# A change to a kernel

A Trainium2 kernel in raw Bass. Each change is traced through the code before it is run; then its result is given, and at the end why.

## The inputs

From the reference program:

~~~python
D_MODEL = 1024
BATCH = 1
SEQ = 1024
DEPTH = 1
N_HEADS = 8
HEAD_DIM = 64
N_KV_HEADS = 2
GROUP = N_HEADS // N_KV_HEADS
ATTN_WIDTH = N_HEADS * HEAD_DIM
KV_WIDTH = 2 * N_KV_HEADS * HEAD_DIM
N_NSA_BRANCHES = 3
CMP_BLOCK = 32
CMP_STRIDE = 16
CMP_HIDDEN = 64
SEL_BLOCK = 64
SEL_TOP_N = 16
WINDOW = 512
Q_BLOCK = 128
POOL_GROUPS = 4
POOL_GROUP_DIM = 128
POOL_WIDTH = POOL_GROUPS * POOL_GROUP_DIM
POOL_WINDOWS = (2, 4, 8, 16)
N_MIXERS = 2
D_FF = 4 * D_MODEL
IN_WIDTH = ATTN_WIDTH + N_NSA_BRANCHES * KV_WIDTH + N_NSA_BRANCHES * N_HEADS + POOL_WIDTH + N_MIXERS * D_MODEL
EPS = 1e-6
NEG = -1e30
FORCE = 1e6
kernel_name = "nsa_pool_gated_hybrid"
_drawn_inputs = setup_inputs
def setup_inputs(seed: int = 0) -> dict:
    key = jax.random.key(seed)
    ks = jax.random.split(key, 16)
    def nrm(k, shape, fan_in):
        return jax.random.normal(k, shape, jnp.float32) * (fan_in ** -0.5)
    def gain(k, shape):
        return 1.0 + 0.02 * jax.random.normal(k, shape, jnp.float32)
    return {
        "x": jax.random.normal(ks[0], (BATCH, SEQ, D_MODEL), jnp.float32),
        "norm1_g": gain(ks[1], (DEPTH, D_MODEL)),
        "w_in": nrm(ks[2], (DEPTH, D_MODEL, IN_WIDTH), D_MODEL),
        "cmp_pe": 0.02 * jax.random.normal(ks[3], (DEPTH, 2, CMP_BLOCK, HEAD_DIM), jnp.float32),
        "cmp_w1": nrm(ks[4], (DEPTH, 2, CMP_BLOCK, HEAD_DIM, CMP_HIDDEN), CMP_BLOCK * HEAD_DIM),
        "cmp_w2": nrm(ks[5], (DEPTH, 2, CMP_HIDDEN, HEAD_DIM), CMP_HIDDEN),
        "w_attn_proj": nrm(ks[6], (DEPTH, ATTN_WIDTH, D_MODEL), ATTN_WIDTH),
        "w_pool": nrm(ks[7], (DEPTH, POOL_GROUPS, POOL_GROUP_DIM, POOL_GROUP_DIM), POOL_GROUP_DIM),
        "pool_scale": gain(ks[8], (DEPTH, POOL_WIDTH)),
        "w_pool_proj": nrm(ks[9], (DEPTH, POOL_WIDTH, D_MODEL), POOL_WIDTH),
        "w_out": nrm(ks[10], (DEPTH, D_MODEL, D_MODEL), D_MODEL),
        "norm2_g": gain(ks[11], (DEPTH, D_MODEL)),
        "w_ff1": nrm(ks[12], (DEPTH, D_MODEL, D_FF), D_MODEL),
        "w_ff2": nrm(ks[13], (DEPTH, D_FF, D_MODEL), D_FF),
        "final_g": gain(ks[14], (D_MODEL,)),
    }
def setup_inputs(seed=0):
    import zlib
    import numpy as np
    out = dict(_drawn_inputs(seed))
    spreads = {}
    factors = {'norm1_g': 4.742,
     'cmp_pe': 200.0,
     'pool_scale': 18.338,
     'norm2_g': 13.312,
     'final_g': 23.653}
    for name, (base, spread) in spreads.items():
        noise = np.random.default_rng([zlib.crc32(name.encode()), seed]).standard_normal(out[name].shape)
        drawn = base * np.exp(spread * noise) if base else spread * noise
        out[name] = __import__('jax').numpy.asarray(drawn.astype(out[name].dtype))
    for name, factor in factors.items():
        out[name] = (out[name] * factor).astype(out[name].dtype)
    return out
~~~

## The kernel

This version passes the check below. Parts that the changes do not touch are left out, as marked.

~~~python
import concourse.bass as bass
from concourse import mybir
from contextlib import ExitStack
def hybrid_trunk(nc, x, norm1_g, w_in, cmp_pe, cmp_w1, cmp_w2, w_attn_proj, w_pool, pool_scale,
                 w_pool_proj, w_out, norm2_g, w_ff1, w_ff2, final_g, out):
    f32 = mybir.dt.float32
    f32r = mybir.dt.float32r
    ALU = mybir.AluOpType
    ACT = mybir.ActivationFunctionType
    P = 128
    S, D = x.shape[1], x.shape[2]
    KT = D // P
    TT = S // P
    HALF = 512
    FF = w_ff1.shape[2]
    HEADS, HD, GROUPS = 8, 64, 2
    GR = HEADS // GROUPS
    WIN_TILES = 512 // P
    NCMP, CSTRIDE, CBLOCK = 63, 16, 32
    CP = 64
    NEG = -1e30
    EPS = 1e-6
    O_GATE = HEADS * HD + 3 * 2 * GROUPS * HD
# ... lines 24 to 27 left out
    U_POOL, U_GATE, U_KC, U_VC, U_KS, U_VS, U_KW, U_VW, U_Q = 0, 4, 5, 6, 7, 8, 9, 10, 11
    N1 = 15
    NZ = N1
# ... lines 31 to 35 left out
    N_MISC = 19
# ... lines 37 to 44 left out
    with ctx:
        def sem(name):
            return ctx.enter_context(nc.semaphore(name))
        START = (nc.sbuf_base + 63) // 64 * 64
        END = nc.sbuf_usable_end
        cursor = [START]
# ... lines 51 to 55 left out
        def place(name, shape, dt=f32):
            off = cursor[0]
            cursor[0] += size_of(shape)
            assert cursor[0] <= END, (name, cursor[0] - END)
            return nc.alloc_sbuf_tensor_at(name, shape, dt, offset=off)
# ... lines 61 to 65 left out
        ident = place("ident", [P, P])
        ones = place("ones", [P, P])
        gcol = place("gcol", [P, 2 * KT + 4])
        g1, g2, psc = gcol[:, 0:KT], gcol[:, KT:2 * KT], gcol[:, 2 * KT:]
        qscale = place("qscale", [P, N1])
        ssum = place("ssum", [P, TT])
        msq = place("msq", [P, TT])
        rms = place("rms", [P, TT])
        rstd = place("rstd", [P, TT])
        gates = place("gates", [P, TT, HEADS, 3])
        cvalid = place("cvalid", [P, 1])
        mx = place("mx", [P, 2, GR, 3])
        nb = place("nb", [P, 2, GR, 3])
        esum = place("esum", [P, 2, GR, 3])
        rs = place("rs", [P, 2, GR, 3])
        ARENA = cursor[0]
        kS = place("kS", [P, GROUPS, S], f32r)
        kW = place("kW", [P, GROUPS, S], f32r)
# ... lines 84 to 90 stand in the diff
        REGION = cursor[0]
        ORDER = [7, 1, 6, 2, 5, 3, 4, 0]
        ITER = [(g, i) for g in range(GROUPS) for i in ORDER]
        NIT = len(ITER)
        def n_slc(i):
            return (i + 1) * P
        def n_win(i):
            return min(i + 1, WIN_TILES + 1) * P
        def n_row(i):
            return n_slc(i) + n_win(i) + CP
# ... lines 101 to 115 stand in the diff
        xt = place("xt", [P, TT, D])
        after_x = cursor[0]
        cw1 = place("cw1", [P, 2, CBLOCK // 2, HD])
# ... lines 119 to 125 stand in the diff
        cursor[0] = REGION
        up = place("up", [P, 4, PAD + S])
        tA = place("tA", [P, PAD + S])
        tB = place("tB", [P, PAD + S])
        icnt = place("icnt", [P, 4, PAD])
# ... lines 131 to 137 stand in the diff
        gtd = place("gtd", [NG, S])
        pe2 = place("pe2", [P, 2, CBLOCK // 2])
        cb = place("cb", [HD, 2])
        cu = place("cu", [HD, 2, P])
        cv = place("cv", [HD, P])
        cz = place("cz", [HD, P])
        kcs = place("kcs", [P, P])
        cursor[0] = ARENA
        yhi = place("yhi", [P, 4, S], f32r)
        ohi = place("ohi", [P, 4, S], f32r)
        olo = place("olo", [P, 4, S], f32r)
        ylo = place("ylo", [P, 4, S], f32r)
        RAW = cursor[0]
        xT = place("xT", [P, KT, S])
        TAIL = cursor[0]
        xr = place("xr", [P, 2, D])
        mg = place("mg", [P, 2, 2, HALF])
        mt = place("mt", [P, 2, HALF])
        ct = place("ct", [P, 2, HALF])
        cursor[0] = QUERIES - size_of([P, 2, S])
        oraw = [None, place("oraw1", [P, 2, S])]
        oraw[0] = place("oraw0", [P, 2, S])
        assert RAW <= QUERIES - size_of([P, 2, S]) and cursor[0] <= TAIL
        cursor[0] = ARENA
        h2hi = place("h2hi", [P, KT, S], f32r)
        h2lo = place("h2lo", [P, KT, S], f32r)
        assert cursor[0] == RAW
        cursor[0] = TAIL
# ... lines 166 to 171 left out
        cursor[0] = ARENA
# ... lines 173 to 179 left out
        proj = nc.dram_tensor("proj_scratch", [N1 * P, S], f32).ap()
# ... lines 181 to 192 left out
        st_proj = [sem("st_proj0"), sem("st_proj1")]
# ... lines 194 to 198 left out
        misc, misc_ev = sem("misc"), sem("misc_ev")
        k_hi, v_hi, gate_tanh = sem("k_hi"), sem("v_hi"), sem("gate_tanh")
        gelu_arg, gelu_tanh = sem("gelu_arg"), sem("gelu_tanh")
        k_ready = sem("k_ready")
        q_in = [sem("q_in0"), sem("q_in1")]
        q_hi, q_lo = sem("q_hi"), sem("q_lo")
        s_slc, s_win, m_slc, m_win = sem("s_slc"), sem("s_win"), sem("m_slc"), sem("m_win")
# ... lines 206 to 225 left out
        def proj_col(n):
            return O_POOL + P * n if n < U_GATE else O_GATE if n == U_GATE else O_GATE - 6 * P + P * (n - U_KC) if n < U_Q \
                else P * (n - U_Q)
        first_block = [0]
        for g, i in ITER:
            first_block.append(first_block[-1] + len(blocks(i)))
        BLOCK_SHARE = (0, 4, 8, 12, 16)
# ... lines 233 to 235 left out
        def chunk(it, r):
            b = blocks(ITER[it][1])
            lo, hi = [round(len(b) * c / 16) for c in BLOCK_SHARE[r:r + 2]]
            return [(first_block[it] + k, k, *b[k]) for k in range(lo, hi)]
        Z_STEPS = 2 * KT - 2
        def branch_cols(i):
            a, b = n_slc(i), n_slc(i) + n_win(i)
            return (0, a), (a, b), (b, b + CP)
# ... lines 244 to 253 left out
        def _(sp):
            def load(n, src, slot):
                sp.wait_ge(w_hi, n - 1)
                sp.wait_ge(w_lo, n - 1)
                sp.dma_start(wraw[:, slot], src).then_inc(w_raw[slot], 16)
            for lo, src in ((0, norm1_g), (KT, norm2_g), (2 * KT, pool_scale)):
                rows = src[0].rearrange("(k p) -> k p", p=P)
                sp.dma_start(grow[lo:lo + rows.shape[0]], rows).then_inc(const_in, 16)
# ... lines 262 to 271 left out
            def load_unit(n):
                if n < N1:
# ... lines 274 to 276 left out
                    load(n, w_in_u[:, :, bass.ds(O_MERGE + (q % 2) * D + (q // 2) * P, P)], n % 2)
                else:
                    load_ab(n, n % 2, n - N3)
            def load_parts(n, slot, low, high):
                sp.wait_ge(w_hi, n - 1)
                sp.wait_ge(w_lo, n - 1)
                sp.dma_start(wraw[:, slot, 0:4], low).then_inc(w_raw[slot], 16)
                sp.dma_start(wraw[:, slot, 4:8], high).then_inc(w_raw[slot], 16)
            def load_ab(n, slot, m):
                load_parts(n, slot, w_ap_u[:, :, bass.ds(P * m, P)], w_pp_u[:, :, bass.ds(P * m, P)])
            def rows(unit):
                sp.wait_ge(st_proj[unit % 2], 16 * (unit // 2 + 1))
                return proj[unit * P:(unit + 1) * P, :]
            def load_shifted(dst, unit, s):
                src = rows(unit).rearrange("(g d) t -> d g t", d=HD)
                sp.dma_start(dst[0:HD], src).then_inc(s, 16)
                sp.dma_start(dst[HD:P, :, 0:S - 1], src[:, :, 1:S]).then_inc(s, 16)
            def load_twice(dst, unit, s):
# ... lines 295 to 300 stand in the diff
                sp.wait_ge(ev[0], n + 1)
                sp.wait_ge(ev[1], n + 1)
                sp.dma_start(proj[n * P:(n + 1) * P, :], stage[:, n % 2]).then_inc(st_proj[n % 2], 16)
                if n == U_GATE:
                    for unit in range(4):
                        src = rows(unit)
                    sp.wait_ge(pad_ready, 1)
                    sp.dma_start(up[:, :, PAD:], proj[0:4 * P, :].rearrange("(k p) t -> p k t", p=P)).then_inc(u_in, 16)
                    sp.dma_start(wp[:], w_pool[0].rearrange("g c d -> c g d")).then_inc(pool_w_in, 16)
                if n == U_KC:
                    sp.dma_start(gtd[:], rows(U_GATE)[0:NG]).then_inc(gate_in, 16)
                if n == U_VC:
                    load_shifted(ldA, U_KC, kc_in)
                if n == U_KS:
                    load_shifted(ldB, U_VC, vc_in)
                if n == 9:
                    sp.wait_ge(misc, 3)
                    sp.dma_start(ldA[:, 0], rows(U_VS)).then_inc(vs_in, 16)
                if n == 10:
                    sp.wait_ge(misc, 5)
                    load_twice(ldB, U_KS, ks_in)
                if n == 11:
                    sp.dma_start(ldA[:, 1], rows(U_VW)).then_inc(vw_in, 16)
# ... lines 324 to 338 stand in the diff
            def store_o(it):
                g, i = ITER[it]
                sp.wait_ge(o_ready, it + 1)
                dst = oscr[g * GR * HD:(g + 1) * GR * HD, i * P:(i + 1) * P].rearrange("(r d) t -> d r t", d=HD)
# ... lines 343 to 351 stand in the diff
                if 1 <= it <= Z_STEPS:
                    store_z(it, 1)
                if it >= 1:
                    store_o(it - 1)
                if it + 2 < NIT:
                    load_q(it + 2)
                if it < Z_STEPS:
                    load_unit(NZ + it + 4)
                    store_z(it + 1, 0)
            def load_o(g):
                for s in range(2):
                    sp.wait_ge(st_o[s], 16 * (NIT // GROUPS // 2) * (g + 1))
                sp.dma_start(oraw[g][:], oscr[g * 2 * P:(g + 1) * 2 * P, :].rearrange("(k p) t -> p k t", p=P)).then_inc(o_in[g], 16)
            zscr_m = zscr.rearrange("(m z p) t -> m p z t", z=2, p=P)
            def load_gates(m, peeled):
                for h in range(2):
                    if not peeled:
# ... lines 369 to 371 left out
            def load_x(t, peeled, slot):
                if not peeled:
                    sp.wait_ge(xr_t, t - 1)
                sp.dma_start(xr[:, slot], x[0, bass.ds(P * t, P), :]).then_inc(xr_in[slot], 16)
            sp.wait_ge(s_win, GR * NIT)
# ... lines 377 to 420 left out
        def _(pool):
# ... lines 422 to 431 left out
            for j in range(4):
                for side in range(2):
                    last = pool.memset(qscale[side * HD:(side + 1) * HD, U_Q + j:U_Q + j + 1],
                                       2.0 ** (2 * j + side + 1) * HD ** -0.5)
            last.then_inc(consts, 1)
            def h_low(t):
                pool.wait_ge(h_hi, t + 1)
                nc.gpsimd.tensor_tensor(alo[:, :, t * P:(t + 1) * P], hraw[:, t % 2],
                                        ahi[:, :, t * P:(t + 1) * P].bitcast(f32), ALU.subtract).then_inc(h_lo, 1)
# ... lines 441 to 446 left out
            link(pool.iota(TC[:], pattern=[[-P, TT], [CSTRIDE, CP]], base=CBLOCK - 1, channel_multiplier=-1,
# ... lines 448 to 452 left out
            link(pool.affine_select(out=TC[:], in_=TC[:], compare_op=ALU.is_ge, fill=NEG, base=-(CBLOCK - 1),
                                    pattern=[[P, TT], [-CSTRIDE, CP]], channel_multiplier=1))
            link(pool.affine_select(out=TW[:, 0:P], in_=TW[:, 0:P], compare_op=ALU.is_gt, fill=NEG, base=0,
                                    pattern=[[1, P]], channel_multiplier=-1))
            link(pool.memset(TC[:, :, NCMP:CP], NEG))
# ... lines 458 to 468 left out
            pool.memset(chid[:, :, :, NCMP:CP], 0.0).then_inc(consts, 1)
# ... lines 470 to 483 left out
        def _(act):
            def split_hi(n, slot, raw_count, first=False):
                act.wait_ge(w_raw[slot], raw_count)
                if not first:
                    act.wait_ge(u_done, 2 * (n - 1))
                nc.scalar.activation(whi[:, slot], wraw[:, slot], ACT.Copy).then_inc(w_hi, 1)
# ... lines 490 to 492 left out
            def h_high(t):
                act.wait_ge(hraw_ready, t + 1)
                nc.scalar.activation(ahi[:, :, t * P:(t + 1) * P], hraw[:, t % 2], ACT.Copy).then_inc(h_hi, 1)
# ... lines 496 to 509 left out
            def evac_proj(n, slot, col, reuse=None):
                act.wait_ge(u_done, 2 * n + 1)
                if reuse is not None:
                    act.wait_ge(st_proj[slot], reuse)
                nc.scalar.activation(stage[:, slot, 0:HALF], psU[:, 2 * slot], ACT.Copy, scale=qscale[:, col]).then_inc(ev[0], 1)
            act.wait_ge(consts, 1)
            act.wait_ge(h_lo, TT)
            step = [0]
            def wait_misc(s):
                assert s == step[0] + 1, (s, step)
                step[0] = s
                act.wait_ge(misc, s)
            def gelu_tanh_of(b):
                act.wait_ge(gelu_arg, b + 1)
                nc.scalar.activation(cz[:, 0:GROUPS * NCMP], cv[:, 0:GROUPS * NCMP], ACT.Tanh, scale=GELU_C).then_inc(gelu_tanh, 1)
            def value_hi(s, vt, q):
                act.wait_ge(misc, s)
                ps = psX[:, (s - 1) % 4].rearrange("p (t g d) -> p t g d", t=4, g=GROUPS)
                nc.scalar.activation(vt[:, 4 * q:4 * q + 4, :, 0:HD], ps, ACT.Copy).then_inc(v_hi, 1)
# ... lines 529 to 536 stand in the diff
                if n == 9:
                    gelu_tanh_of(1)
                if n == 11:
                    value_hi(15, vS, 0)
                    value_hi(16, vS, 1)
                    key_hi(kS, ldB, ks_in)
                if n == 12:
                    act.wait_ge(misc, 17)
                    nc.scalar.activation(gate_t[:], psX[:, 16 % 4, 0:TT * NG], ACT.Tanh, scale=0.5).then_inc(gate_tanh, 1)
                    value_hi(18, vW, 0)
# ... lines 547 to 557 stand in the diff
                if k == 0:
                    act.wait_ge(nb_ready, it * GR + r + 1)
                nc.scalar.activation(PB[it % 2][:, r, lo:hi], PB[it % 2][:, r, lo:hi], ACT.Exp,
                                     scale=2.0 ** -(g * GR + r + 1), bias=nb[:, it % 2, r, k:k + 1],
                                     accum_out=esum[:, it % 2, r, k:k + 1]).then_inc(exp_done, 1)
            def prob_hi(B, kind):
                rows = CP if kind == "cmp" else P
                act.wait_ge(t_done, B + 1)
                if B >= 2:
                    act.wait_ge(pv_done, B - 1)
                nc.scalar.activation(pth[0:rows, B % 2], psX[0:rows, B % 2], ACT.Copy).then_inc(pt_hi, 1)
            def out_half(it):
                act.wait_ge(pv_done, first_block[it + 1])
                if it >= 1:
                    act.wait_ge(o_ready, it)
                nc.scalar.activation(otmp[:], psX[HD:P, 2], ACT.Copy).then_inc(o_half, 1)
            def gate_hi(q, h):
                act.wait_ge(u_done, 2 * (NZ + q) + h + 1)
                if q:
# ... lines 577 to 589 stand in the diff
                        gate_hi(it, 1)
                    if r == 0 and it < Z_STEPS:
                        split_hi(NZ + it + 2, (NZ + it) % 2, raw_need(NZ + it + 2))
                    if r == 2 and it < Z_STEPS:
                        gate_hi(it + 1, 0)
                    if r == 2 and it + 2 < NIT:
                        query_hi(it + 2)
                    todo = chunk(it, r)
                    for k in range(max(len(todo), 3)):
                        if k < len(todo):
                            prob_hi(todo[k][0], todo[k][2])
                        if k < 3 and it + 1 < NIT:
                            exponentials(it + 1, r, k)
                out_half(it)
            def part_hi(dst, src):
                nc.scalar.activation(dst, src, ACT.Copy).then_inc(yo_hi, 1)
            split_hi(N3, N3 % 2, raw_need(N3))
            for h in range(2):
                part_hi(yhi[:, :, h * HALF:(h + 1) * HALF], yraw[:, :, h * HALF:(h + 1) * HALF])
            gate_hi(2 * KT - 1, 0)
# ... lines 610 to 614 left out
            gate_hi(2 * KT - 1, 1)
            act.wait_ge(yo_lo, 5)
            def mixed(n, slot, m, t_slot, need, tile):
                split_hi(n + 1, (slot + 1) % 2, need)
                act.wait_ge(xr_t, m + 1)
                nc.scalar.activation(xT[:, 0:4, bass.ds(P * m, P)],
                                     psX[:, 2 * t_slot].rearrange("p (k t) -> p k t", k=4), ACT.Copy).then_inc(xT_a, 1)
                for h in range(2):
                    act.wait_ge(c_sum, 2 * m + h + 1)
                    nc.scalar.activation(ahi[:, bass.ds(m, 1), h * HALF:(h + 1) * HALF], ct[:, h:h + 1], ACT.Copy,
# ... lines 625 to 629 left out
            def out_evac(m):
                for h in range(2):
                    act.wait_ge(res[h], m + 1)
                    nc.scalar.activation(h2hi[:, bass.ds(m, 1), h * HALF:(h + 1) * HALF], xT[:, bass.ds(m, 1), h * HALF:(h + 1) * HALF],
                                         ACT.Copy, scale=g2[:, bass.ds(m, 1)]).then_inc(h2_hi, 1)
# ... lines 635 to 639 left out
            def up_evac(n, u, s, t):
# ... lines 641 to 643 left out
                for h in range(2):
                    act.wait_ge(rsq_ready, s + h + 1)
                    nc.scalar.activation(ahi[:, bass.ds(t, 1), h * HALF:(h + 1) * HALF], rsq[:, h:h + 1], ACT.Copy).then_inc(hid_hi, 1)
# ... lines 647 to 676 left out
        def _(dve):
# ... lines 678 to 682 left out
            def split_lo(n, slot):
                dve.wait_ge(w_hi, n + 1)
                nc.vector.tensor_tensor(wlo[:, slot], wraw[:, slot], whi[:, slot].bitcast(f32), ALU.subtract).then_inc(w_lo, 1)
# ... lines 686 to 714 left out
            def evac_proj(n, slot, col, reuse=None):
                dve.wait_ge(u_done, 2 * n + 2)
                if reuse is not None:
                    dve.wait_ge(st_proj[slot], reuse)
                nc.vector.tensor_scalar(stage[:, slot, HALF:], psU[:, 2 * slot + 1], qscale[:, col], None, ALU.mult).then_inc(ev[1], 1)
# ... lines 720 to 725 left out
            def pool_mix(k):
# ... lines 727 to 734 left out
                nc.vector.tensor_tensor(up[:, k, PAD:], dst[:, PAD:], up[:, k, PAD:], ALU.subtract).then_inc(pooled, 1)
                dve.wait_ge(pooled, k + 1)
            def take_y(s):
                k, h = s // 2, s % 2
                ps = wait_misc()
                nc.vector.tensor_scalar(yraw[:, k, h * HALF:(h + 1) * HALF], ps, psc[:, k:k + 1], None,
                                        ALU.mult).then_inc(misc_ev, 1)
            def value_lo(vt, q, count):
                ps = wait_misc().rearrange("p (t g d) -> p t g d", t=4, g=GROUPS)
                dve.wait_ge(v_hi, count)
                nc.vector.tensor_tensor(vt[:, 4 * q:4 * q + 4, :, HD:], ps, vt[:, 4 * q:4 * q + 4, :, 0:HD].bitcast(f32),
                                        ALU.subtract).then_inc(misc_ev, 1)
            def key_lo(b, dst, src):
                dve.wait_ge(k_hi, b + 1)
                nc.vector.tensor_tensor(dst[HD:P], src[HD:P], dst[HD:P].bitcast(f32), ALU.subtract).then_inc(k_ready, 1)
            n2 = GROUPS * NCMP
            def hidden(b):
                ps = wait_misc()
                link(nc.vector.tensor_scalar(cu[:, b, 0:n2], ps[0:HD, 0:n2], cb[:, b:b + 1], None, ALU.add))
                link(nc.vector.tensor_tensor(cv[:, 0:n2], cu[:, b, 0:n2], cu[:, b, 0:n2], ALU.mult))
                link(nc.vector.tensor_scalar(cv[:, 0:n2], cv[:, 0:n2], 0.044715, 1.0, ALU.mult, ALU.add))
                nc.vector.tensor_tensor(cv[:, 0:n2], cv[:, 0:n2], cu[:, b, 0:n2], ALU.mult).then_inc(gelu_arg, 1)
                dve.wait_ge(gelu_tanh, b + 1)
                nc.vector.scalar_tensor_tensor(out=chid[:, b, :, 0:NCMP], in0=cz[:, 0:n2].rearrange("p (g c) -> p g c", g=GROUPS),
                                               scalar=1.0, in1=cu[:, b, 0:n2].rearrange("p (g c) -> p g c", g=GROUPS),
                                               op0=ALU.add, op1=ALU.mult).then_inc(misc_ev, 1)
            def compressed(b):
                ps = wait_misc()[:, 0:P]
                if b == 0:
                    link(nc.vector.tensor_scalar(kcs[:], ps, 0.5, None, ALU.mult))
                    link(nc.vector.tensor_copy(kC[:].rearrange("p g c -> p (g c)"), kcs[:]))
                    nc.vector.tensor_tensor(kC[HD:P].rearrange("p g c -> p (g c)"), kcs[HD:P],
                                            kC[HD:P].rearrange("p g c -> p (g c)").bitcast(f32), ALU.subtract).then_inc(misc_ev, 1)
                else:
                    link(nc.vector.tensor_scalar(kcs[0:CP], ps[0:CP], 0.5, None, ALU.mult))
# ... lines 770 to 777 stand in the diff
                    nc.vector.reciprocal(icnt[:], icnt[:]).then_inc(icnt_ready, 1)
                    dve.wait_ge(icnt_ready, 1)
                if n == 5:
                    dve.wait_ge(u_in, 16)
                    pool_mix(0)
                    pool_mix(1)
                if n == 6:
                    ps = wait_misc()
                    nc.vector.tensor_copy(pe2[:].rearrange("p b j -> p (b j)"), ps[:, 0:CBLOCK]).then_inc(misc_ev, 1)
                    pool_mix(2)
                if n == 7:
                    ps = wait_misc()
                    nc.vector.tensor_copy(cb[:], ps[0:HD, 0:2]).then_inc(misc_ev, 1)
                    pool_mix(3)
                if n == 8:
                    dve.wait_ge(consts, 2)
                    hidden(0)
                if n == 9:
                    compressed(0)
                    hidden(1)
                if n == 10:
                    compressed(1)
                    for s in range(4):
                        take_y(s)
                if n == 11:
                    for s in range(4, 8):
                        take_y(s)
                    value_lo(vS, 0, 1)
                    value_lo(vS, 1, 2)
                    key_lo(0, kS, ldB)
                if n == 12:
                    wait_misc()
                    dve.wait_ge(gate_tanh, 1)
                    link(nc.vector.tensor_scalar(gates[:].rearrange("p t h b -> p (t h b)"), gate_t[:], 1.0, 0.5, ALU.add, ALU.mult))
                    nc.vector.tensor_scalar(gates[:, 0, :, 0:1], gates[:, 0, :, 0:1], cvalid[:, 0:1], None, ALU.mult).then_inc(misc_ev, 1)
                    value_lo(vW, 0, 3)
# ... lines 814 to 822 stand in the diff
                head = g * GR + r
                row = PB[it % 2]
                a, b = n_slc(i), n_slc(i) + n_win(i)
                if it >= 2 and r == 0:
                    dve.wait_ge(t_done, first_block[it - 1])
                dve.wait_ge(s_slc, e + 1)
                nc.vector.tensor_tensor_reduce(out=row[:, r, 0:a], in0=psS0[:, 0:a], in1=T1[:, S - a:S], scale=1.0, scalar=-3e38,
                                               op0=ALU.add, op1=ALU.max, accum_out=mx[:, it % 2, r, 0:1]).then_inc(m_slc, 1)
                dve.wait_ge(s_win, e + 1)
                nc.vector.tensor_tensor_reduce(out=row[:, r, a:b], in0=psS1[:, 0:b - a], in1=TW[:, (WIN_TILES + 1) * P - (b - a):],
                                               scale=1.0, scalar=-3e38, op0=ALU.add, op1=ALU.max, accum_out=mx[:, it % 2, r, 1:2])
                nc.vector.tensor_tensor_reduce(out=row[:, r, b:b + CP], in0=psS1[:, b - a:b - a + CP], in1=TC[:, i], scale=1.0,
                                               scalar=-3e38, op0=ALU.add, op1=ALU.max, accum_out=mx[:, it % 2, r, 2:3]).then_inc(m_win, 1)
                dve.wait_ge(m_win, e + 1)
                nc.vector.tensor_scalar(nb[:, it % 2, r], mx[:, it % 2, r], -2.0 ** -(head + 1), None, ALU.mult).then_inc(nb_ready, 1)
            def weights(it, r):
                g, i = ITER[it]
                head = g * GR + r
                w = rs[:, it % 2, r]
                row = PB[it % 2]
                dve.wait_ge(exp_done, 3 * (it * GR + r + 1))
                link(nc.vector.reciprocal(w, esum[:, it % 2, r]))
                nc.vector.tensor_tensor(w[:, 0:2], gates[:, i, head, 1:3], w[:, 0:2], ALU.mult)
                link(nc.vector.tensor_tensor(w[:, 2:3], gates[:, i, head, 0:1], w[:, 2:3], ALU.mult))
                for k, (lo, hi) in enumerate(branch_cols(i)):
                    last = nc.vector.tensor_scalar(row[:, r, lo:hi], row[:, r, lo:hi], w[:, k:k + 1], None, ALU.mult)
                last.then_inc(p_ready, 1)
            def prob_lo(B, kind):
                rows = CP if kind == "cmp" else P
                dve.wait_ge(pt_hi, B + 1)
                nc.vector.tensor_tensor(ptl[0:rows, B % 2], psX[0:rows, B % 2], pth[0:rows, B % 2].bitcast(f32),
                                        ALU.subtract).then_inc(pt_lo, 1)
            def out_sum(it):
                dve.wait_ge(o_half, it + 1)
                if it >= 2:
# ... lines 858 to 865 stand in the diff
                    weights(0, r - 1)
            weights(0, GR - 1)
            for it in range(NIT):
                for r in range(GR):
                    if it + 1 < NIT:
                        maxima(it + 1, r)
                    if r == 1 and it < Z_STEPS:
                        split_lo(NZ + it + 2, (NZ + it) % 2)
                    if r == 0 and it:
                        out_sum(it - 1)
                    if r == 2 and it + 2 < NIT:
                        query_lo(it + 2)
                    todo = chunk(it, r)
                    own = min(len(todo), 3) if r == GR - 1 else None
                    for k in range(len(todo) + 1):
                        if k == W_POS and r and it + 1 < NIT or k == len(todo) < W_POS and r and it + 1 < NIT:
                            weights(it + 1, r - 1)
# ... lines 883 to 887 left out
            def part_lo(dst, src, hi, count):
                dve.wait_ge(yo_hi, count)
                nc.vector.tensor_tensor(dst, src, hi.bitcast(f32), ALU.subtract).then_inc(yo_lo, 1)
# ... lines 891 to 900 left out
            def mix(n, slot, m, t_slot, need):
                split_lo(n + 1, (slot + 1) % 2)
# ... lines 903 to 915 left out
                for h in range(2):
                    cols = slice(h * HALF, (h + 1) * HALF)
                    dve.wait_ge(c_hi, 2 * m + h + 1)
                    nc.vector.scalar_tensor_tensor(out=alo[:, bass.ds(m, 1), cols], in0=ct[:, h:h + 1], scalar=0.5,
                                                   in1=ahi[:, bass.ds(m, 1), cols].bitcast(f32), op0=ALU.mult,
                                                   op1=ALU.subtract).then_inc(c_lo, 1)
# ... lines 922 to 928 left out
            def out_evac(n, u, m, s):
# ... lines 930 to 934 left out
                for h in range(2):
                    cols = slice(h * HALF, (h + 1) * HALF)
                    dve.wait_ge(h2_hi, s + h + 1)
                    nc.vector.scalar_tensor_tensor(out=h2lo[:, bass.ds(m, 1), cols], in0=xT[:, bass.ds(m, 1), cols],
                                                   scalar=g2[:, bass.ds(m, 1)], in1=h2hi[:, bass.ds(m, 1), cols].bitcast(f32),
                                                   op0=ALU.mult, op1=ALU.subtract).then_inc(h2_lo, 1)
# ... lines 941 to 945 left out
            def up_evac(s, c, t):
# ... lines 947 to 949 left out
                for h in range(2):
                    dve.wait_ge(hid_hi, s + h + 1)
                    nc.vector.tensor_tensor(alo[:, bass.ds(t, 1), h * HALF:(h + 1) * HALF], rsq[:, h:h + 1],
                                            ahi[:, bass.ds(t, 1), h * HALF:(h + 1) * HALF].bitcast(f32), ALU.subtract).then_inc(hid_lo, 1)
# ... lines 954 to 1006 left out
        def _(pe):
            def three(ps, slot, k, w, hi, lo, cols, start, stop):
                nc.tensor.matmul(ps, whi[:, slot, w], hi[:, k, cols], start=start, stop=False)
                nc.tensor.matmul(ps, whi[:, slot, w], lo[:, k, cols], start=False, stop=False)
                return nc.tensor.matmul(ps, wlo[:, slot, w], hi[:, k, cols], start=False, stop=stop)
            def unit(n, slot, hi, lo, bank, before=None):
                pe.wait_ge(w_lo, n + 1)
                for h in range(2):
                    for k in range(KT):
                        if before:
                            before(h, k)
                        last = three(psU[:, bank + h], slot, k, k, hi, lo, slice(h * HALF, (h + 1) * HALF), k == 0, k == KT - 1)
# ... lines 1019 to 1039 left out
            def bank():
                if step[0] >= 4:
                    pe.wait_ge(misc_ev, step[0] - 3)
# ... lines 1043 to 1050 left out
            def encodings_hidden():
                pe.wait_ge(misc_ev, 1)
# ... lines 1053 to 1057 left out
            def hidden(br, src, s):
                pe.wait_ge(s, 32)
                b = bank()
                for j in range(J):
                    rhs = src[:, :, 2 * j:2 * j + CSTRIDE * (NCMP - 1) + 1:CSTRIDE]
                    last = nc.tensor.matmul(b[0:HD, 0:GROUPS * NCMP], cw1[:, br, j], rhs, start=(j == 0), stop=(j == J - 1))
                last.then_inc(misc, 1)
            def compressed(br):
                pe.wait_ge(misc_ev, step[0])
                b = bank()
                if br == 0:
                    last = nc.tensor.matmul(b[:, 0:GROUPS * CP], cw2[:, 0], chid[:, 0].rearrange("p g c -> p (g c)"), start=True, stop=True)
                else:
                    for g in range(GROUPS):
                        last = nc.tensor.matmul(b[0:CP, g * HD:(g + 1) * HD], chid[:, 1, g], cw2[:, 1, 0:HD], start=True, stop=True)
# ... lines 1073 to 1077 left out
            def value_turn(src, s, q):
# ... lines 1079 to 1081 left out
                for t in range(4):
                    last = nc.tensor.transpose(b[:, t * P:(t + 1) * P], src[:, (4 * q + t) * P:(4 * q + t + 1) * P], ident[:])
# ... lines 1084 to 1090 left out
            for n in range(N1):
                unit(n, n % 2, ahi, alo, 2 * (n % 2), proj_before(n, n))
# ... lines 1093 to 1101 left out
                if n == 10:
                    compressed(1)
                    assert step[0] == N_CMP
# ... lines 1105 to 1107 left out
                if n == 11:
                    for s in range(4, 8):
                        pool_product(s // 2, s % 2)
                    assert step[0] == N_Y
# ... lines 1112 to 1117 left out
            assert step[0] == N_MISC, step[0]
            def scores(it, r):
                g, i = ITER[it]
                e = it * GR + r
                s = it % 2
                if r == 0:
                    pe.wait_ge(q_lo, it + 1)
# ... lines 1125 to 1127 left out
                for c in range(0, a, HALF):
                    n = min(HALF, a - c)
                    nc.tensor.matmul(psS0[:, c:c + n], qh[:, s, r], kS[:, g, c:c + n], start=True, stop=False)
                    last = nc.tensor.matmul(psS0[:, c:c + n], ql[:, s, r], kS[:, g, c:c + n], start=False, stop=True)
# ... lines 1132 to 1134 left out
                for c in range(0, w, HALF):
                    n = min(HALF, w - c)
                    ks = kW[:, g, a - w + c:a - w + c + n]
                    nc.tensor.matmul(psS1[:, c:c + n], qh[:, s, r], ks, start=True, stop=False)
                    nc.tensor.matmul(psS1[:, c:c + n], ql[:, s, r], ks, start=False, stop=True)
                nc.tensor.matmul(psS1[:, w:w + CP], qh[:, s, r], kC[:, g], start=True, stop=False)
                nc.tensor.matmul(psS1[:, w:w + CP], ql[:, s, r], kC[:, g], start=False, stop=True).then_inc(s_win, 1)
            def turn(it, B, kind, kb):
                g, i = ITER[it]
                if B >= 2:
                    pe.wait_ge(pt_lo, B - 1)
                width = CP if kind == "cmp" else P
                col = prob_col(i, kind, kb)
                for r in range(GR):
                    last = nc.tensor.transpose(psX[0:width, B % 2, r * P:(r + 1) * P], PB[it % 2][:, r, col:col + width], ident[:])
                last.then_inc(t_done, 1)
            def values(it, B, kind, kb):
                g, i = ITER[it]
                first, final = B == first_block[it], B == first_block[it + 1] - 1
                if first and it >= 1:
                    pe.wait_ge(o_ready, it)
                pe.wait_ge(pt_lo, B + 1)
                v = {"slc": vS[:, kb, g], "win": vW[:, kb, g], "cmp": vC[:, g]}[kind]
                rows = CP if kind == "cmp" else P
                nc.tensor.matmul(psX[:, 2], v, pth[0:rows, B % 2], start=first, stop=False)
                nc.tensor.matmul(psX[:, 2], v, ptl[0:rows, B % 2], start=False, stop=final).then_inc(pv_done, 1)
            def gates(q, lo, hi):
                n, slot = NZ + q, (NZ + q) % 2
                for h, k in [divmod(c, KT) for c in range(lo, hi)]:
                    if h == 0 and k == 0:
                        pe.wait_ge(w_lo, n + 1)
                    if k == 0 and (q or h):
                        pe.wait_ge(z_ready, 2 * q + h)
                    last = three(psX[:, 3], slot, k, k, ahi, alo, slice(h * HALF, (h + 1) * HALF), k == 0, k == KT - 1)
# ... lines 1169 to 1180 stand in the diff
                    if it + 1 < NIT:
                        scores(it + 1, r)
                    todo = chunk(it, r)
                    g0, g1 = GATE_SHARE[r:r + 2]
                    lead = (GATE_LEAD if r == 0 else 0) if todo else g1 - g0
                    share = [g0 + lead + (g1 - g0 - lead) * k // max(1, 2 * len(todo)) for k in range(2 * len(todo) + 1)]
                    if it < Z_STEPS:
                        gates(it + 1, g0, g0 + lead)
                    if r == 0:
                        pe.wait_ge(p_ready, GR * (it + 1))
                    for k, (B, _k, kind, kb) in enumerate(todo):
                        turn(it, B, kind, kb)
                        if it < Z_STEPS:
                            gates(it + 1, share[2 * k], share[2 * k + 1])
                        if pending:
                            values(*pending.pop())
                        pending.append((it, B, kind, kb))
                        if it < Z_STEPS:
                            gates(it + 1, share[2 * k + 1], share[2 * k + 2])
                if pending:
                    values(*pending.pop())
            gates(2 * KT - 1, 0, 2 * KT)
            pe.wait_ge(m_slc, GR * NIT)
            pe.wait_ge(m_win, GR * NIT)
            def mixers(n, slot, m, t_slot, peeled):
# ... lines 1206 to 1217 left out
                def pool_part(h):
                    for k in range(4):
                        three(psU[:, 2 * h + 1], slot, k, 4 + k, yhi, ylo, slice(h * HALF, (h + 1) * HALF), k == 0, k == 3)
                def attention_part(h):
                    for k in range(4):
                        if peeled == 0 and k % 2 == 0:
                            pe.wait_ge(yo_lo, 3 if k == 0 else 4 + h)
                        last = three(psU[:, 2 * h], slot, k, k, ohi, olo, slice(h * HALF, (h + 1) * HALF), k == 0, k == 3)
# ... lines 1226 to 1251 left out
            for u in range(2):
                unit(N4 + u, (N4 + u) % 2, ahi, alo, 2 * u, out_before(u, True))
            with pe.Fori(1, KT // 2) as j:
                for u in range(2):
                    unit(N4 + u + 2 * j, (N4 + u) % 2, ahi, alo, 2 * u, out_before(2 * j + u, False))
# ... lines 1257 to 1278 left out
            def mlp_round(r, first_round=False):
                for which, before, hi, lo in ((0, up_before, h2hi, h2lo), (1, down_before, ahi, alo)):
                    n = N5 + KT * which
                    for u in range(2):
                        unit(n + u + 2 * KT * r, (n + u) % 2, hi, lo, 2 * u, before(r, u, True))
                    if first_round and which == 0:
                        norm2_sums()
                    with pe.Fori(1, KT // 2) as j:
                        for u in range(2):
                            unit(n + u + 2 * j + 2 * KT * r, (n + u) % 2, hi, lo, 2 * u, before(r, 2 * j + u, False))
# ... lines 1289 to 1303 left out
def kernel(**inputs):
# ... lines 1305 to 1310 left out
    for name in _INS:
        a = _np.ascontiguousarray(inputs[name])
        arrays[f"in_{name}_dram"] = a
        args.append(nc.dram_tensor(f"in_{name}_dram", a.shape, _mybir.dt.from_np(a.dtype), kind="ExternalInput").ap())
    for i, (shape, dtype) in enumerate(_OUTS):
        dt = _mybir.dt.from_np(_np.dtype(dtype))
        args.append(nc.dram_tensor(f"out_{i}_dram", shape, dt, kind="ExternalOutput").ap())
# ... lines 1318 to 1321 left out
~~~

## The check

Each version is built for the chip and then run in the instruction-level simulator with its race detector on. The run must end, and the outputs must be finite and agree with the reference within bounds. A version can fail by a data race, a semaphore race, a deadlock, NaN or inf, wrong values, a read of memory that it has not written, or a refusal by the build. The simulator fills memory that was never written with NaN and refuses most reads of bytes that still belong to an earlier tile.

## Change 1, to the kernel above

~~~diff
--- before.py
+++ after.py
@@ -84,7 +84,6 @@
         kC = place("kC", [P, GROUPS, CP], f32r)
         vS = place("vS", [P, TT, GROUPS, 2 * HD], f32r)
         vW = place("vW", [P, TT, GROUPS, 2 * HD], f32r)
-        vC = place("vC", [CP, GROUPS, 2 * HD], f32r)
         T1 = place("T1", [P, S])
         TW = place("TW", [P, (WIN_TILES + 1) * P])
         TC = place("TC", [P, TT, CP])
@@ -101,15 +100,18 @@
         def blocks(i):
             return [("slc", kb) for kb in range(i + 1)] + \
                    [("win", kb) for kb in range(i + 1 - n_win(i) // P, i + 1)] + [("cmp", 0)]
-        PB = [place("prob0", [P, GR, n_row(7)]), place("prob1", [P, GR, n_row(3)])]
+        PB = [place("prob0", [P, GR, n_row(7)])]
+        ostg = place("ostg", [HD, 2, GR * P])
+        vC = place("vC", [CP, GROUPS, 2 * HD], f32r)
         QUERIES = cursor[0]
         qraw = place("qraw", [P, 2, GR, P])
         qh = place("qh", [P, 2, GR, P], f32r)
         ql = place("ql", [P, 2, GR, P], f32r)
+        STAGE = cursor[0]
+        PB.append(place("prob1", [P, GR, n_row(3)]))
         pth = place("pth", [P, 2, GR * P], f32r)
         ptl = place("ptl", [P, 2, GR * P], f32r)
         otmp = place("otmp", [HD, GR * P])
-        ostg = place("ostg", [HD, 2, GR * P])
         zst = place("zst", [P, 2, HALF])
         yraw = place("yraw", [P, 4, S])
         cursor[0] = REGION
@@ -119,7 +121,8 @@
         cw2 = place("cw2", [HD, 2, 2 * HD])
         pet = place("pet", [CBLOCK // 2, 2, 2 * HD])
         chid = place("chid", [HD, 2, GROUPS, CP])
-        after_c = cursor[0]
+        assert after_x == QUERIES and cursor[0] <= STAGE
+        cursor[0] = STAGE
         hraw = place("hraw", [P, 2, KT, P])
         sqj = place("sqj", [P, D])
         grow = place("grow", [2 * KT + 4, P])
@@ -131,7 +134,7 @@
         wp = place("wp", [P, 4, P])
         gate_t = place("gate_t", [P, TT * NG])
         assert cursor[0] <= after_x
-        cursor[0] = after_c
+        cursor[0] = STAGE
         stage = place("stage", [P, 2, S])
         ldA = place("ldA", [P, GROUPS, S])
         ldB = place("ldB", [P, GROUPS, S])
@@ -295,6 +298,14 @@
                 src = rows(unit).rearrange("(g d) t -> d g t", d=HD)
                 for side in range(2):
                     sp.dma_start(dst[side * HD:(side + 1) * HD], src).then_inc(s, 16)
+            def load_q(it):
+                g, i = ITER[it]
+                if it >= 2:
+                    sp.wait_ge(q_lo, it - 1)
+                src = proj[U_Q * P + g * GR * HD:U_Q * P + (g + 1) * GR * HD, i * P:(i + 1) * P]
+                for side in range(2):
+                    sp.dma_start(qraw[side * HD:(side + 1) * HD, it % 2], src.rearrange("(r d) t -> d r t", d=HD)) \
+                        .then_inc(q_in[it % 2], 16)
             load_unit(2)
             load_unit(3)
             for n in range(N1):
@@ -324,15 +335,12 @@
                 if n == 13:
                     sp.wait_ge(misc, N_MISC)
                     load_twice(ldA, U_KW, kw_in)
+                    for unit in (U_Q, U_Q + 1):
+                        src = rows(unit)
+                    sp.wait_ge(misc_ev, N_MISC)
+                    load_q(0)
+                    load_q(1)
                 load_unit(n + 4)
-            def load_q(it):
-                g, i = ITER[it]
-                if it >= 2:
-                    sp.wait_ge(q_lo, it - 1)
-                src = proj[U_Q * P + g * GR * HD:U_Q * P + (g + 1) * GR * HD, i * P:(i + 1) * P]
-                for side in range(2):
-                    sp.dma_start(qraw[side * HD:(side + 1) * HD, it % 2], src.rearrange("(r d) t -> d r t", d=HD)) \
-                        .then_inc(q_in[it % 2], 16)
             def store_z(q, h):
                 sp.wait_ge(z_ready, 2 * q + h + 1)
                 sp.dma_start(zscr[q * P:(q + 1) * P, h * HALF:(h + 1) * HALF], zst[:, h]).then_inc(st_z[h], 16)
@@ -343,9 +351,6 @@
                 sp.dma_start(dst, ostg[:, it % 2].rearrange("d (r t) -> d r t", r=GR)).then_inc(st_o[it % 2], 16)
             for s in range(2):
                 sp.wait_ge(st_proj[s], 16 * ((N1 + 1 - s) // 2))
-            sp.wait_ge(k_ready, 2)
-            load_q(0)
-            load_q(1)
             store_z(0, 0)
             store_z(0, 1)
             for it in range(NIT):
@@ -529,8 +534,16 @@
             def key_hi(dst, src, s):
                 act.wait_ge(s, 32)
                 nc.scalar.activation(dst[:], src[:], ACT.Copy).then_inc(k_hi, 1)
+            def query_hi(it):
+                act.wait_ge(q_in[it % 2], 32 * (it // 2 + 1))
+                if it >= 2:
+                    act.wait_ge(s_win, GR * (it - 1))
+                nc.scalar.activation(qh[:, it % 2], qraw[:, it % 2], ACT.Copy).then_inc(q_hi, 1)
             for n in range(N1):
                 split_hi(n + 1, (n + 1) % 2, raw_need(n + 1), first=(n == 0))
+                if n == N1 - 1:
+                    query_hi(0)
+                    query_hi(1)
                 evac_proj(n, n % 2, slice(n, n + 1), 16 * (n // 2) if n >= 2 else None)
                 if n == 8:
                     gelu_tanh_of(0)
@@ -547,11 +560,6 @@
                     value_hi(19, vW, 1)
                 if n == 13:
                     key_hi(kW, ldA, kw_in)
-            def query_hi(it):
-                act.wait_ge(q_in[it % 2], 32 * (it // 2 + 1))
-                if it >= 2:
-                    act.wait_ge(s_win, GR * (it - 1))
-                nc.scalar.activation(qh[:, it % 2], qraw[:, it % 2], ACT.Copy).then_inc(q_hi, 1)
             def exponentials(it, r, k):
                 g, i = ITER[it]
                 lo, hi = branch_cols(i)[k]
@@ -577,13 +585,12 @@
                     act.wait_ge(st_z[h], 16 * q)
                 nc.scalar.activation(zst[:, h], psX[:, 3], ACT.Tanh, scale=0.5).then_inc(z_ready, 1)
             split_hi(NZ + 1, (NZ + 1) % 2, raw_need(NZ + 1))
-            gate_hi(0, 0)
-            query_hi(0)
-            query_hi(1)
-            gate_hi(0, 1)
             for r in range(GR):
                 for k in range(3):
                     exponentials(0, r, k)
+                if r == 0:
+                    gate_hi(0, 0)
+            gate_hi(0, 1)
             for it in range(NIT):
                 for r in range(GR):
                     if r == 0 and 1 <= it <= Z_STEPS:
@@ -770,8 +777,14 @@
                     kv = kcs[0:CP].rearrange("c (g d) -> c g d", g=GROUPS)
                     link(nc.vector.tensor_copy(vC[:, :, 0:HD], kv))
                     nc.vector.tensor_tensor(vC[:, :, HD:], kv, vC[:, :, 0:HD].bitcast(f32), ALU.subtract).then_inc(misc_ev, 1)
+            def query_lo(it):
+                dve.wait_ge(q_hi, it + 1)
+                nc.vector.tensor_tensor(ql[:, it % 2], qraw[:, it % 2], qh[:, it % 2].bitcast(f32), ALU.subtract).then_inc(q_lo, 1)
             for n in range(N1):
                 split_lo(n + 1, (n + 1) % 2)
+                if n == N1 - 1:
+                    query_lo(0)
+                    query_lo(1)
                 evac_proj(n, n % 2, slice(n, n + 1), 16 * (n // 2) if n >= 2 else None)
                 if n == 0:
                     dve.wait_ge(pad_ready, 1)
@@ -814,9 +827,6 @@
                     value_lo(vW, 1, 4)
                 if n == 13:
                     key_lo(1, kW, ldA)
-            def query_lo(it):
-                dve.wait_ge(q_hi, it + 1)
-                nc.vector.tensor_tensor(ql[:, it % 2], qraw[:, it % 2], qh[:, it % 2].bitcast(f32), ALU.subtract).then_inc(q_lo, 1)
             def maxima(it, r):
                 g, i = ITER[it]
                 e = it * GR + r
@@ -858,8 +868,6 @@
                     dve.wait_ge(st_o[it % 2], 16 * (it // 2))
                 nc.vector.tensor_tensor(ostg[:, it % 2], psX[0:HD, 2], otmp[:], ALU.add).then_inc(o_ready, 1)
             split_lo(NZ + 1, (NZ + 1) % 2)
-            query_lo(0)
-            query_lo(1)
             for r in range(GR):
                 maxima(0, r)
                 if r:
@@ -1169,12 +1177,13 @@
                     if k == KT - 1:
                         last.then_inc(u_done, 1)
             pe.wait_ge(misc_ev, N_MISC)
-            gates(0, 0, 2 * KT)
+            gates(0, 0, 2)
             pe.wait_ge(ev[0], N1)
             pe.wait_ge(ev[1], N1)
             pe.wait_ge(k_ready, 2)
-            for r in range(GR):
+            for r, (lo, hi) in enumerate(((2, 6), (6, 10), (10, 13), (13, 2 * KT))):
                 scores(0, r)
+                gates(0, lo, hi)
             pending = []
             for it in range(NIT):
                 for r in range(GR):
~~~

### Trace

1. Hunks in order.
- vC leaves the fixed area, so T1, TW, TC and REGION drop 1024 B.
- prob0, ostg and vC now sit before QUERIES; prob1 moves behind ql, at the new mark STAGE.
- cw1, cw2, pet and chid lie over qraw/qh/ql, with an assert; hraw starts at STAGE.
- stage, ldA and ldB start at STAGE.
- SP: load_q is defined earlier; load_q(0) and load_q(1) move to n == 13 after `sp.wait_ge(misc_ev, N_MISC)`; the k_ready wait and old calls go.
- ACT: query_hi(0/1) move to n == 14 before evac_proj; gate_hi(0, 0) follows the first exponentials and gate_hi(0, 1) follows all of them.
- DVE: query_lo(0/1) move to n == 14.
- PE: gates(0) is cut into 0-2, 2-6, 6-10, 10-13 and 13-16 around scores(0, r).

2. Do the asserts hold? prob0 is 4*1728*4 = 27648 B, ostg 4096, vC 1024: together 32768, exactly xt. So after_x == QUERIES. cw1 8192 + cw2 1024 + pet 1024 + chid 1024 = 11264, within the 12288 of the three query tensors. STAGE is REGION+45056. The old after_c was (REGION+1024)+44032, the same address. From ARENA, REGION is 8192+8192+512+8192+8192+4096+2560+2048 = 41984 and QUERIES 74752. Then QUERIES-8192 = 66560 against RAW = 65536, and 82944 against TAIL = 98304. All hold. prob1, pth, ptl, otmp and zst end at REGION+76800, where yraw started before too, so no space is gained or lost there.

3. Is vC safe at REGION+31744..32768? It overlays the end of xt, whose use precedes h_lo of all tiles; compressed(1) writes vC at n == 10, long after PE began its units. The up group (up, tA, tB, icnt, wp, gate_t) is about 28 KB for a PAD near 16 and stays below vC; PAD's line is left out, but 40 B per column leaves wide room. prob0 ends at 27648 and ostg at 31744, so attention leaves vC alone. oraw1 covers prob0's tail, ostg and vC, but load_o(1) waits for both st_o at 128, after all pv_done and ostg reads. oraw0 covers qraw and qh; `sp.wait_ge(s_win, GR * NIT)` stands before the left-out section that follows. Closed as far as printed.

4. Can early load_q overwrite live cw1? Misc steps count pe2 1, cb 2, hidden 3, compressed 4, hidden 5, compressed 6, y 7-14, vS 15-16, gate 17, vW 18-19. misc_ev 19 comes from the last value_lo at n == 12, after every PE read of cw1, cw2, pet and chid. qh (ACT) follows q_in; ql (DVE) follows q_hi. Data: g = 0 needs units 11 and 12. `rows` waits st_proj[1] >= 96 and st_proj[0] >= 112. Unit 13's store is already issued on st_proj[1]; could its increments stand in for unit 11's? Both evac_proj(13) calls waited for st_proj[1] >= 96, and SP waited ev >= 14 before that store. The count was full first. Closed.

5. Does the n == 13 wait deadlock? misc_ev 19 needs DVE, ACT and PE at n == 12 and vw_in from n == 11. ACT's query_hi at n == 14 needs SP's n == 13 work, which needs ev >= 14 only. No cycle.

6. Is the gates split circular? gates(0) c = 8 sits in 6-10, after scores(0, 1), and waits z_ready 1. gate_hi(0, 0) waits u_done 31, given at c = 7, and the r = 0 exponentials, which need maxima(0, 0), fed by scores(0, 0). c = 15 gives u_done 32 for gate_hi(0, 1). gates(1) later waits z_ready 2. The accumulating group stays in psX bank 3, apart from psS0 and psS1, so the interrupted chain keeps its bits. Closed.

7. What lay under prob1, and who finishes with it? prob1 now covers STAGE..STAGE+17408: stage slot 0 (0..4096), stage slot 1 (4096..8192), ldA, and 1024 B of ldB. ldA and ldB: ACT reads precede k_hi, on which DVE's key_lo waits; PE's reads precede misc. These close.

8. The stage: unit 14 is in slot 0, unit 13 in slot 1. SP issues `sp.dma_start(proj[n * P:(n + 1) * P, :], stage[:, n % 2])` after ev >= 15 for n = 14. Its completion is st_proj[0] = 128. Who waits for it? evac_proj(14) waits only 16*7 = 112, unit 12's store. SP's own post-loop wait takes 128 and 112. In the old code load_q(0) followed that wait, so q_in, q_hi, q_lo and scores carried it to every engine. Now load_q(0) and load_q(1) are issued at n == 13, before unit 14's store exists.

9. First write there: maxima(1, 0), DVE, at it = 0. ITER[1] is i = 1, a = 256, b = 512, row 576. It writes `row[:, r, 0:a]`, prob1 bytes 0..1024, over slot 0; the whole row reaches 2304. Row 1 starts at 4352, in slot 1. `if it >= 2` skips the t_done wait. What remains is s_slc 5, from scores(1, 0): q_lo 2 (from loads of n == 13), and hidden lines 1125-1127, which the diff does not touch.

10. Does another path carry st_proj 128? After its waits SP does store_z(0, 0), store_z(0, 1), load_q(2) and load_unit(19). st_z is first awaited by gate_hi(1, 0), ACT at it = 0, r == 2. Unit 19 and q_in for it = 2 are later still. DVE up to maxima(1, 0) waits w_hi 17 (unit 16, issued at n == 12), s_slc, s_win, m_win and exp_done. ACT's exponentials wait nb_ready, and gate_hi(0, h) has no st_z wait for q = 0. PE waits ev, k_ready and z_ready. ev shows stage was written, not that the DMA has read it. k_ready 2 comes from kW, loaded at n == 13. No path exists in the printed lines. Queue placement would not help: the Trainium skill's DMA page says only a completion semaphore orders a dependent access.

11. Is it only theoretical? Four maxima of 1728 columns and weights lie between, so the DMA usually lands first and values would look right. Still nothing orders DMA read against DVE write.

12. Ranking: the only fault found is the missing order between the last stage store and prob1's first write, present on every schedule as an unordered pair. Layout, deadlock, semaphore counts and gate timing close. Forecast: the race detector reports a data race on the stage/prob1 bytes.

Verdict before the run: it fails with a data race (chance of passing: 17 in 100).

### Result

The version failed with a data race.

~~~text
RaceCondition: Single-core race (core 0)
WRITE(prob1_82) without proper synchronization with prior op READ(stage_102) that updates st_proj0 to 128, but this WRITE only waited on st_proj0 >= 112. The prior op is SDMA packets on HWDGE queue of SP (qSPDynamicHW) engines 0,1,2,3,4,5,6,7,8,9,10,11,12,13,14,15 (#64 on engine 0).
Prior Instruction I-281 :  SP DMACopy wait:S[ev1]>=15 out=[dt.float32@proj_scratch_set+1835008:[[1024, 128], [1, 1024]]] in=[dt.float32@stage_102_set:[[2048, 128], [1, 1024]]] queue=qSPDynamicHW mode=Copy oob_is_err=True cce_op=AluOpType.bypass single_packet=False ant_dge_precooked=True  update:S[st_proj0]+=16
Current Instruction I-2850 : DVE TENSOR_TENSOR_REDUCE_ADD_MAX wait:S[s_slc]>=5 out=[dt.float32@prob1_82_set:[[4352, 128], [1, 256]], dt.float32@mx_64_set+12:[[24, 128], [1, 1]]] in=[dt.float32@psU_set:[[2048, 128], [1, 256]], dt.float32@T1_73_set+768:[[1024, 128], [1, 256]], -300000000000000000000000000000000000000, 1] isa_opcode=174 verify=True op_name=TENSOR_TENSOR_REDUCE_ADD_MAX rd1_en=True subdim=0 shape=CustomDveShape.TTSS imm2=0.0 row=1 perf_max=0 stateful=False 
~~~

## Trying a fix

Steps 8 and 9 found this fault: READ(stage_102) is unit 14's store, raising st_proj0 to 128; WRITE(prob1_82) is maxima(1, 0), and 112 is DVE's wait in evac_proj(14). DVE needs the final count, 128 for st_proj[0], before its first prob1 write; the wait for 112 on st_proj[1] is taken along with it.

~~~diff
--- before.py
+++ after.py
@@ -834,4 +834,7 @@
                 row = PB[it % 2]
                 a, b = n_slc(i), n_slc(i) + n_win(i)
+                if it == 1 and r == 0:
+                    for s in range(2):
+                        dve.wait_ge(st_proj[s], 16 * ((N1 + 1 - s) // 2))
                 if it >= 2 and r == 0:
                     dve.wait_ge(t_done, first_block[it - 1])
~~~

All of prob1 is first written by maxima(1, r), after both waits, and ACT's exponentials follow nb_ready. The counts, 128 and 112, are those SP awaits, and both stores need only ev, so no cycle forms. Query loads stay early. The remaining risk is a hidden second fault: xr at TAIL now covers prob1's last 6144 bytes, and the order of its loads rests on left-out lines; the old overlap with pth makes a sufficient wait likely. Chance of passing: 84 in 100.

The patched version passed the check.

The run confirms that the two DVE waits order both stores before prob1's first write; the patched version was not run on a chip. It is a cure and keeps the whole change. The wait for 112 stands at r = 0, though slot 1 is first overwritten at r = 1. "both stores need only ev" is false: in SP's order unit 14's store also follows misc 19 and misc_ev 19. "All of prob1 is first written by maxima(1, r)" is false too: those calls write 576 of the 1088 columns of each row, and the other columns are first written by later `maxima` calls, which DVE also runs after both waits. The remark on `xr` guessed at left-out lines.

## Why change 1 failed

The rule is in the Trainium skill's DMA page: only the full completion count shows that a DMA is done. Before the change, SP's loop after the projections took that count, and `load_q(0)` came after it, so q_in, q_hi, q_lo and the scores carried the order to DVE.

On a chip nothing orders the two either. A late store would put score values into unit 14's rows of `proj`, which are queries of group 1. Four maxima passes come first, so it would likely win the race; not run.

The trace in hindsight. Steps 8 to 10 decided it: the missing count, the early `load_q`, and the search for another path.

Step 5 is false in "which needs ev >= 14 only": SP's work at n == 13 also waits for misc 19, misc_ev 19 and st_proj[0] 112 (st_proj[1] 96 as well). Its finding of no cycle stands.

Step 9 rested in part on left-out PE lines, and step 3 on left-out SP lines. Unit 13's store against `maxima(1, 1)` is not named by the message, and the repair's wait for 112 on `st_proj[1]` orders it too. The patched version's pass settles the layout, deadlock and gate-split doubts for the simulator.

To carry over. When a load is moved ahead of a block of completion waits, or a buffer is re-laid over a DMA source, check what still orders the last store of each slot before the first write over that slot.
